# A change to a kernel

A Trainium2 kernel in raw Bass. Each change is traced through the code before it is run; then its result is given, and at the end why.

## The inputs

From the reference program:

~~~python
D_MODEL = 1024
BATCH = 1
SEQ = 1024
DEPTH = 1
HEAD_DIM = 64
CONV_WIDTH = D_MODEL // 2
CONV_K = 3
N_Q_HEADS = (D_MODEL // 2) // HEAD_DIM
N_KV_HEADS = 2
Q_PER_KV = N_Q_HEADS // N_KV_HEADS
ATTN_WIDTH = N_Q_HEADS * HEAD_DIM
KV_WIDTH = N_KV_HEADS * HEAD_DIM
MIX_WIDTH = CONV_WIDTH + ATTN_WIDTH
IN_WIDTH = 3 * CONV_WIDTH + ATTN_WIDTH + 2 * KV_WIDTH
WINDOW = 128
BLOCK = 128
N_BUCKETS = 32
MAX_DISTANCE = 128
N_EXPERTS = 32
TOP_K = 4
D_FF = D_MODEL
SWIGLU_LIMIT = 7.0
SWIGLU_ALPHA = 1.702
MOE_BLOCK = 128
EPS = 1e-5
kernel_name = "hymba_conv_swa_sink_t5_moe_block"
_drawn_inputs = setup_inputs
def setup_inputs(seed: int = 0) -> dict:
    key = jax.random.key(seed)
    ks = jax.random.split(key, 20)
    f32 = jnp.float32
    nrm = lambda k, shape, s: jax.random.normal(k, shape, f32) * s
    return {
        "x": nrm(ks[0], (BATCH, SEQ, D_MODEL), 1.0),
        "norm_mix": 1.0 + nrm(ks[1], (DEPTH, D_MODEL), 0.02),
        "w_in": nrm(ks[2], (DEPTH, D_MODEL, IN_WIDTH), D_MODEL ** -0.5),
        "b_in": nrm(ks[3], (DEPTH, IN_WIDTH), 0.02),
        "conv_w": nrm(ks[4], (DEPTH, CONV_K, CONV_WIDTH), CONV_K ** -0.5),
        "q_norm": 1.0 + nrm(ks[5], (DEPTH, HEAD_DIM), 0.02),
        "k_norm": 1.0 + nrm(ks[6], (DEPTH, HEAD_DIM), 0.02),
        "sinks": nrm(ks[7], (DEPTH, N_Q_HEADS), 1.0),
        "rel_bias": nrm(ks[8], (N_BUCKETS, N_Q_HEADS), 0.1),
        "out_norm_conv": 1.0 + nrm(ks[9], (DEPTH, CONV_WIDTH), 0.02),
        "out_norm_attn": 1.0 + nrm(ks[10], (DEPTH, ATTN_WIDTH), 0.02),
        "w_out": nrm(ks[11], (DEPTH, MIX_WIDTH, D_MODEL), MIX_WIDTH ** -0.5),
        "b_out": nrm(ks[12], (DEPTH, D_MODEL), 0.02),
        "norm_ffn": 1.0 + nrm(ks[13], (DEPTH, D_MODEL), 0.02),
        "w_router": nrm(ks[14], (DEPTH, D_MODEL, N_EXPERTS), D_MODEL ** -0.5),
        "b_router": nrm(ks[15], (DEPTH, N_EXPERTS), 0.01),
        "w1": nrm(ks[16], (DEPTH, N_EXPERTS, D_MODEL, 2 * D_FF), D_MODEL ** -0.5),
        "b1": nrm(ks[17], (DEPTH, N_EXPERTS, 2 * D_FF), 0.02),
        "w2": nrm(ks[18], (DEPTH, N_EXPERTS, D_FF, D_MODEL), D_FF ** -0.5),
        "b2": nrm(ks[19], (DEPTH, N_EXPERTS, D_MODEL), 0.02),
    }
def setup_inputs(seed=0):
    import zlib
    import numpy as np
    out = dict(_drawn_inputs(seed))
    spreads = {}
    factors = {'sinks': 5.325, 'b1': 6.852, 'b2': 7.921}
    for name, (base, spread) in spreads.items():
        noise = np.random.default_rng([zlib.crc32(name.encode()), seed]).standard_normal(out[name].shape)
        drawn = base * np.exp(spread * noise) if base else spread * noise
        out[name] = __import__('jax').numpy.asarray(drawn.astype(out[name].dtype))
    for name, factor in factors.items():
        out[name] = (out[name] * factor).astype(out[name].dtype)
    return out
~~~

## The kernel

This version passes the check below. Parts that the changes do not touch are left out, as marked.

~~~python
from contextlib import ExitStack
import numpy as np
import concourse.bass as bass
from concourse import mybir
ALU = mybir.AluOpType
ACT = mybir.ActivationFunctionType
F32 = mybir.dt.float32
BF16 = mybir.dt.bfloat16
I32 = mybir.dt.int32
U32 = mybir.dt.uint32
AX_X = mybir.AxisListType.X
P = 128
D = 1024
S = 1024
NB = S // P
KD = D // P
CW = 512
CC = CW // P
HD = 64
NH = 8
HALF = NH // 2
NKV = 2
AW = NH * HD
KVW = NKV * HD
# ... lines 25 to 28 left out
NE = 32
# ... lines 30 to 40 left out
PW = 256
# ... lines 42 to 46 left out
C_ID, C_TRI, C_IOTA, C_ONES, C_E, C_PART, C_TOK, C_HOT = 0, 128, 256, 512, 640, 672, 673, 721
# ... lines 48 to 74 left out
    def __init__(self, sem, unit=1, credit=0):
        self.sem, self.unit, self.credit = sem, unit, credit
# ... lines 77 to 79 left out
class Steps:
    def __init__(self, sem, per):
        self.sem, self.per, self.n = sem, per, 0
    def did(self, ins):
        ins.then_inc(self.sem, 1)
        self.n += 1
    def value(self, t):
        return t * self.per + self.n
# ... lines 88 to 91 left out
def head_of(s):
    return HALF * (s // HALF) + 2 * (s % 2) + s % HALF // 2
def mixer(nc, x_rows, out_rows, h2_rows, rel_rows, norm_mix, w_in, b_in, conv_w, q_norm, k_norm, sinks,
          rel_bias, out_norm_conv, out_norm_attn, w_out, b_out, norm_ffn, w_router, b_router, const,
          cst, tri_b, ones_b, picked, gates, before):
    ident = cst[:, C_ID:C_ID + P]
    with ExitStack() as ctx:
        def sb(name, shape, dt=F32):
            return ctx.enter_context(nc.sbuf_tensor(name, shape, dt))
        def ps(name, shape):
            return ctx.enter_context(nc.psum_tensor(name, shape, F32))
        all_sems = []
        def sem(name):
            all_sems.append(ctx.enter_context(nc.semaphore(name)))
            return all_sems[-1]
        credited = []
        def event(name, unit=1, credit=0):
            e = Event(sem(name), unit, credit)
            if credit:
                credited.append(e)
            return e
        w_in_sb = sb("w_in_sb", [P, KD, IN_W])
        w_out_sb = sb("w_out_sb", [P, KD, D])
        w_router_sb = sb("w_router_sb", [P, KD, NE])
        norm_ffn_row = sb("norm_ffn_row", [P, D])
# ... lines 117 to 121 left out
        attn_g_col = vectors[:, 36:40]
        q_norm_col = vectors[:, 40:41]
        k_norm_col = vectors[:, 41:42]
        b_qkv_row = sb("b_qkv_row", [P, AW + 2 * KVW])
        b_out_row = sb("b_out_row", [P, D])
        b_router_row = sb("b_router_row", [P, NE])
        q_scale_col = sb("q_scale_col", [P, 1])
        sink_row = sb("sink_row", [P, NH])
        rel_bias_sb = sb("rel_bias_sb", [NBUCKET, NH])
        rel_bias_slots = sb("rel_bias_slots", [NBUCKET, NH])
        sink_slots = sb("sink_slots", [P, NH])
        minus_half = sb("minus_half", [P, NH + NKV])
        bias_prev = sb("bias_prev", [P, NH, P])
        bias_all = sb("bias_all", [P, NH, 2 * P])
        x_in = sb("x_in", [P, D])
        x_res = sb("x_res", [P, D])
        junk = sb("junk", [P, D])
        xn = sb("xn", [P, D])
        hT = sb("hT", [P, KD, P])
        qk = sb("qk", [P, AW + KVW])
        qk_sq = sb("qk_sq", [P, AW + KVW])
        qn = sb("qn", [P, AW])
        kn = sb("kn", [P, NKV, 2, HD])
        qT = sb("qT", [P, NH // 2, P])
        kT = sb("kT", [P, NKV, 2, P])
        v_keys = sb("v_keys", [P, 2, KVW])
        conv_u = sb("conv_u", [P, 2, P])
        conv_x = sb("conv_x", [P, CC, P + 2])
        conv_t = sb("conv_t", [P, 3, P])
        conv_y = sb("conv_y", [P, CC, P])
# ... lines 152 to 159 stand in the diff
        h2T = sb("h2T", [P, KD, P])
        small = sb("small", [P, 160])
        rel_const = x1[:, 0:2 * REL_W + P]
        vector_rows = h2[0:42, 0:P]
        rel_row = h2T[:].rearrange("p k q -> p (k q)")[0:NH, 0:REL_W]
        best_i = sb("best_i", [P, 8], U32)
        hot = sb("hot", [P, TOP_K, NE])
        hot_g = sb("hot_g", [P, TOP_K, NE])
# ... lines 168 to 171 left out
        ss_x, ms_x, rstd_x = cols(1), cols(1), cols(1)
        ss_qk, ms_qk, rstd_qk = cols(NH + NKV), cols(NH + NKV), cols(NH + NKV)
        top, neg_top, sink_gap, sink_exp = cols(NH), cols(NH), cols(NH), cols(NH)
        row_sum, denom, rdenom = cols(NH), cols(NH), cols(NH)
        ss_ca, ms_ca, rstd_ca = cols(2), cols(2), cols(2)
        ss_f, ms_f, rstd_f = cols(1), cols(1), cols(1)
# ... lines 178 to 181 left out
        conv_ss = sb("conv_ss", [P, P])
        ps_q = ps("ps_q", [P, 512])
        ps_kv = ps("ps_kv", [P, 512])
        ps_c = ps("ps_c", [P, 2, 512])
        ps_s = ps("ps_s", [P, 2048])
# ... lines 187 to 192 stand in the diff
        qkv_w_loaded = [sem(f"qkv_w_loaded{i}") for i in range(2)]
        conv_w_loaded = [sem(f"conv_w_loaded{c}") for c in range(CC)]
        out_w_loaded = sem("out_w_loaded")
# ... lines 196 to 207 left out
        x_squared = event("x_squared")
# ... lines 209 to 216 left out
        v_ready = event("v_ready")
# ... lines 218 to 222 left out
        conv_done = [event(f"conv_done{c}") for c in range(CC)]
        u_ready = [event(f"u_ready{c}") for c in range(CC)]
        conv_out = [event(f"conv_out{c}", 1, 1) for c in range(CC)]
        conv_squared = event("conv_squared")
        conv_scaled = event("conv_scaled")
        conv_summed = event("conv_summed")
        qk_turned = event("qk_turned")
        k_shifted = event("k_shifted")
        qT_ready = event("qT_ready")
        scored = [event(f"scored_{i}") for i in ("first", "second")]
# ... lines 233 to 246 stand in the diff
        res_loaded = event("res_loaded", 16)
        res_biased = event("res_biased")
        conv_mixed = event("conv_mixed")
        attn_mixed = event("attn_mixed")
        x1_ready = event("x1_ready", 1, 1)
        x1_squared = event("x1_squared")
# ... lines 253 to 259 left out
        conv_joined = event("conv_joined")
        routed = event("routed")
        logits_read = event("logits_read", 1, 1)
# ... lines 263 to 269 stand in the diff
        ctx.callback(clear_sems, nc, all_sems)
        block = ctx.enter_context(nc.Block())
        early = [
            (rel_const, const[:, C_HOT:C_W]),
            (rel_bias_sb[:], rel_bias),
            (sink_row[:], sinks[0].partition_broadcast(P)),
            (cst[:], const[:, 0:C_HOT]),
            (vector_rows[0:8, :], norm_mix.rearrange("o (k p) -> (o k) p", p=P)),
# ... lines 278 to 284 stand in the diff
            (vector_rows[41:42, HD:P], k_norm),
        ]
        late = [
# ... lines 288 to 293 left out
        def wait(eng, e, t):
            eng.wait_ge(e.sem, e.of(t))
        @block.sync
        def _(sp):
            w_rows = w_in[0].rearrange("(k p) n -> p k n", p=P)
            sp.dma_start(x_in[:], x_rows[0:P, :]).then_inc(x_loaded.sem, 16)
            for dst, src in early:
                sp.dma_start(dst, src).then_inc(early_loaded, 16)
            for i in range(2):
                part = slice(i * KD // 2, (i + 1) * KD // 2)
                sp.dma_start(w_in_sb[:, part, QKV0:IN_W], w_rows[:, part, QKV0:IN_W]).then_inc(qkv_w_loaded[i], 16)
            sp.dma_start(b_qkv_row[:], b_in[0, QKV0:IN_W].partition_broadcast(P)).then_inc(qkv_b_loaded, 16)
            sp.wait_ge(rel_made, 1)
            sp.dma_start(rel_rows, rel_row).then_inc(rel_stored, 16)
            def load_conv_w(c):
                for j in range(3):
                    first = j * CW + c * P
                    sp.dma_start(w_in_sb[:, :, first:first + P], w_rows[:, :, first:first + P]).then_inc(conv_w_loaded[c], 16)
            load_conv_w(0)
            sp.wait_ge(rel_stored, 16)
            slanted = bass.AP(tensor=rel_rows.tensor, offset=0, ap=[[1, P], [REL_W, NH], [1, 2 * P]])
            sp.dma_start(probs[:], slanted).then_inc(bias_loaded, 16)
            for c in range(1, CC):
# ... lines 317 to 323 stand in the diff
            def load_residual(t):
                wait(sp, x1_ready, t - 1)
                sp.dma_start(x_res[:], x_rows[bass.ds(t * P, P), :]).then_inc(res_loaded.sem, 16)
            with sp.Fori(0, NB - 1) as t:
# ... lines 328 to 331 left out
        def _(pool):
# ... lines 333 to 336 left out
            nc.gpsimd.memset(v_keys[:], 0.0).then_inc(cleared, 1)
# ... lines 338 to 341 left out
            def rsqrt(mean, t, src, dst, done):
                wait(pool, mean, t)
                nc.gpsimd.tensor_tensor(dst, src, minus_half[:, 0:src.shape[1]], ALU.pow).then_inc(done.sem, 1)
# ... lines 345 to 348 left out
            def add_taps_pool(t, c):
# ... lines 350 to 354 left out
                pool.wait_ge(pstep.sem, pstep.value(t))
                pstep.did(nc.gpsimd.tensor_tensor(conv_t[:, 1, :], conv_t[:, 2, :], conv_t[:, 1, :], ALU.add))
                pool.wait_ge(pstep.sem, pstep.value(t))
                nc.gpsimd.tensor_tensor(conv_t[:, 2, :], conv_t[:, 1, :], conv_t[:, 0, :], ALU.add).then_inc(tapped[c].sem, 1)
            def one_block(t, more, first=False):
# ... lines 360 to 362 left out
                if first:
                    wait(pool, biased[1], t)
                    nc.gpsimd.tensor_tensor(bias_all[:, :, 0:P], bias_prev[:],
                                            cst[:, C_ONES:C_ONES + P].unsqueeze(1).broadcast_to([P, NH, P]),
                                            ALU.mult).then_inc(bias_switched, 1)
                add_taps_pool(t, 3)
                for i in range(CC):
                    wait(pool, conv_out[i], t)
                wait(pool, conv_mixed, t - 1)
                nc.gpsimd.tensor_tensor(conv_s[:], conv_y[:], conv_g_col.unsqueeze(2).broadcast_to([P, CC, P]),
# ... lines 373 to 384 left out
                one_block(t, True)
            one_block(NB - 1, False)
        @block.scalar
        def _(act):
            def prepare(n):
                wait(act, x_loaded, n)
                nc.scalar.activation(junk[:], x_in[:], ACT.Square, accum_out=ss_x).then_inc(x_squared.sem, 1)
                wait(act, x_rstd, n)
                nc.scalar.activation(xn[:], x_in[:], ACT.Copy, scale=rstd_x).then_inc(x_normed.sem, 1)
            def square_qk(n):
                wait(act, qk_ready, n)
                nc.scalar.activation(qk_sq[:], qk[:], ACT.Square).then_inc(qk_squared.sem, 1)
            def add_u_bias(t, c):
                wait(act, conv_done[c], t)
                if c < 2:
                    wait(act, conv_out[c + 2], t - 1)
                else:
# ... lines 402 to 407 stand in the diff
            square_qk(0)
            act.wait_ge(scale_made, 1)
# ... lines 410 to 416 stand in the diff
                nc.scalar.activation(kT[:, :, 1, :], ps_s[:, 512:512 + 2 * P].rearrange("p (v k) -> p v k", v=2),
# ... lines 418 to 437 stand in the diff
                wait(act, h2_ready, t)
                act.dma_start(h2_rows[bass.ds(t * P, P), :], h2[:]).then_inc(stored.sem, 16)
                for i in range(2):
                    wait(act, h2_turned[i], t)
                    nc.scalar.copy(h2T[:, 4 * i:4 * i + 4, :], ps_s[:, 512 * i:512 * i + 512].rearrange(
# ... lines 443 to 448 left out
                nc.scalar.activation(exp4, best[:, 0:TOP_K], ACT.Exp, bias=neg_best,
                                     accum_out=sum4).then_inc(best_exped.sem, 1)
# ... lines 451 to 455 left out
        def _(dve):
            def mean(ss, ms, width):
                return nc.vector.tensor_scalar(ms, ss, 1.0 / width, EPS, ALU.mult, ALU.add)
            def x_to_mean(n):
                wait(dve, x_squared, n)
                mean(ss_x, ms_x, D).then_inc(x_mean.sem, 1)
# ... lines 462 to 467 left out
            def read_qkv(n):
# ... lines 469 to 473 left out
                nc.vector.tensor_copy(v_keys[:, 0, :], v_keys[:, 1, :]).then_inc(v_shifted.sem, 1)
                wait(dve, v_shifted, n)
                nc.vector.tensor_tensor(v_keys[:, 1, :], ps_kv[:, KVW:2 * KVW], b_qkv_row[:, AW + KVW:],
                                        ALU.add).then_inc(v_ready.sem, 1)
            def norm_qk(n):
# ... lines 479 to 482 left out
                mean(ss_qk, ms_qk, HD).then_inc(qk_mean.sem, 1)
# ... lines 484 to 492 left out
            def gate_input(t, c):
                wait(dve, conv_done[c], t)
                wait(dve, u_ready[c], t)
                nc.vector.scalar_tensor_tensor(out=conv_x[:, c, 2:], in0=ps_c[:, c % 2, P:2 * P],
                                               scalar=b_in_col[:, CC + c:CC + c + 1], in1=conv_u[:, c % 2, :],
                                               op0=ALU.add, op1=ALU.mult).then_inc(gated[c].sem, 1)
            def add_taps(t, c):
                wait(dve, gated[c], t)
                then_wait(t, nc.vector.tensor_scalar(conv_t[:, 0, :], conv_x[:, c, 2:], conv_w_col[:, 2, c:c + 1],
                                                     None, ALU.mult))
                then_wait(t, nc.vector.scalar_tensor_tensor(
                    out=conv_t[:, 1, :], in0=conv_x[:, c, 1:P + 1], scalar=conv_w_col[:, 1, c:c + 1],
                    in1=conv_t[:, 0, :], op0=ALU.mult, op1=ALU.add))
                nc.vector.scalar_tensor_tensor(
                    out=conv_t[:, 2, :], in0=conv_x[:, c, 0:P], scalar=conv_w_col[:, 0, c:c + 1],
                    in1=conv_t[:, 1, :], op0=ALU.mult, op1=ALU.add).then_inc(tapped[c].sem, 1)
            def gate_output(t, c):
                wait(dve, tapped[c], t)
                nc.vector.scalar_tensor_tensor(out=conv_y[:, c, :], in0=ps_c[:, c % 2, 0:P], scalar=b_in_col[:, c:c + 1],
                                               in1=conv_t[:, 2, :], op0=ALU.add, op1=ALU.mult).then_inc(conv_out[c].sem, 1)
            def then_wait(t, ins):
                vstep.did(ins)
                dve.wait_ge(vstep.sem, vstep.value(t))
            def add_bias(t, i):
                part = slice(i * HALF, (i + 1) * HALF)
                nc.vector.tensor_tensor(probs[:, part, :], ps_heads[:, part, :], bias_all[:, part, :],
                                        ALU.add).then_inc(biased[i].sem, 1)
            def find_top(t, i):
                part = slice(i * HALF, (i + 1) * HALF)
                then_wait(t, nc.vector.tensor_tensor(top[:, part], denom[:, part], sink_slots[:, part], ALU.max))
# ... lines 523 to 528 stand in the diff
            nc.vector.tensor_copy(sink_slots[:].rearrange("p (g b a) -> p g b a", g=2, b=2),
                                  sink_row[:].rearrange("p (g a b) -> p g b a", g=2, b=2)).then_inc(slots_made, 1)
            nc.vector.tensor_copy(rel_bias_slots[:].rearrange("p (g b a) -> p g b a", g=2, b=2),
                                  rel_bias_sb[:].rearrange("p (g a b) -> p g b a", g=2, b=2)).then_inc(slots_made, 1)
            dve.wait_ge(rel_summed, 1)
            nc.vector.tensor_tensor(rel_row, ps_s[0:NH, 0:REL_W], rel_const[0:NH, REL_W:2 * REL_W],
                                    ALU.add).then_inc(rel_made, 1)
            dve.wait_ge(vectors_turned, 1)
            nc.vector.tensor_copy(vectors[:], ps_s[:, 512:554]).then_inc(vectors_ready, 1)
# ... lines 538 to 544 left out
            nc.vector.tensor_copy(bias_prev[:], ps_heads[:, :, 0:P]).then_inc(bias_flipped, 1)
            nc.vector.tensor_copy(bias_all[:, :, P:2 * P], ps_heads[:, :, P:2 * P]).then_inc(bias_flipped, 1)
            dve.wait_ge(bias_flipped, 2)
            nc.vector.tensor_copy(tri_b[:], cst[:, C_TRI:C_TRI + P])
            nc.vector.tensor_copy(ones_b[:], cst[:, C_ONES:C_ONES + P])
# ... lines 550 to 605 stand in the diff
                wait(dve, conv_mixed, t)
                wait(dve, ca_rstd, t)
                wait(dve, res_biased, t)
                wait(dve, stored, t - 1)
                dve.wait_ge(late_loaded, all_late)
                then_wait(t, nc.vector.scalar_tensor_tensor(out=x1[:], in0=ps_s[:, 0:D], scalar=rstd_ca[:, 0:1],
                                                            in1=x_res[:], op0=ALU.mult, op1=ALU.add))
                wait(dve, attn_mixed, t)
                nc.vector.scalar_tensor_tensor(out=x1[:], in0=ps_s[:, D:2 * D], scalar=rstd_ca[:, 1:2],
                                               in1=x1[:], op0=ALU.mult, op1=ALU.add).then_inc(x1_ready.sem, 1)
                if more:
                    read_hT(t + 1, 1)
                wait(dve, x1_squared, t)
                mean(ss_f, ms_f, D).then_inc(f_mean.sem, 1)
                wait(dve, f_rstd, t)
                nc.vector.scalar_tensor_tensor(out=h2[:], in0=x1[:], scalar=rstd_f, in1=norm_ffn_row[:],
# ... lines 622 to 642 left out
                then_wait(t, nc.vector.reciprocal(rsum4, sum4))
                then_wait(t, nc.vector.tensor_scalar(gate4, exp4, rsum4, None, ALU.mult))
                then_wait(t, nc.vector.tensor_tensor(hot_g[:], hot[:], gate4.unsqueeze(2).broadcast_to([P, TOP_K, NE]),
# ... lines 646 to 654 left out
        def _(pe):
# ... lines 656 to 659 left out
            def project_q(n):
                for k in range(KD):
# ... lines 662 to 664 left out
                    pe.matmul(ps_q[:], hT[:, k, :], w_in_sb[:, k, QKV0:QKV0 + AW], start=(k == 0), stop=(k == KD - 1))
            def project_kv(n, ks=range(KD)):
                for k in ks:
                    last = pe.matmul(ps_kv[:, 0:2 * KVW], hT[:, k, :], w_in_sb[:, k, QKV0 + AW:IN_W],
# ... lines 669 to 671 left out
            def route_quarters(t):
                for r in range(2):
                    wait(pe, h2T_ready[r], t)
                    for g in range(4):
                        k = 4 * r + g
                        last = pe.matmul(ps_parts[g * NE:(g + 1) * NE, :], w_router_sb[:, k, :], h2T[:, k, :],
                                         start=(r == 0), stop=(r == 1), tile_position=(0, g * NE))
                last.then_inc(parts_routed.sem, 1)
            def project_conv(t, c, parts=range(3)):
                pe.wait_ge(conv_w_loaded[c], 48)
                for j in parts:
                    for k in range(KD):
                        first = j * CW + c * P
                        last = pe.matmul(ps_c[:, c % 2, j * P:(j + 1) * P], w_in_sb[:, k, first:first + P],
# ... lines 686 to 706 stand in the diff
                      start=True, stop=True).then_inc(rel_summed, 1)
            pe.transpose(ps_s[:, 512:554], vector_rows, ident[0:42, 0:42]).then_inc(vectors_turned, 1)
            wait(pe, x_normed, 0)
# ... lines 710 to 715 left out
            for i in range(4):
                last = pe.matmul(ps_s[:, i * 512:(i + 1) * 512], rel_const[:, 2 * REL_W:], probs[:, 2 * i:2 * i + 2, :].rearrange(
                    "p h k -> p (h k)"), start=True, stop=True)
# ... lines 719 to 725 stand in the diff
                    pe.transpose(ps_s[:, i * P:(i + 1) * P], qn[:, i * P:(i + 1) * P], ident)
                for i in range(NKV):
# ... lines 728 to 735 stand in the diff
                    h = head_of(s)
                    a = HD * (h % 2)
                    last = pe.matmul(ps_heads[:, s, :], qT[a:a + HD, h // 2, :],
                                     kT[a:a + HD, h // (NH // NKV), :, :].rearrange("p j k -> p (j k)"),
# ... lines 740 to 781 stand in the diff
                    project_q(t + 1)
                wait(pe, h2_ready, t)
                for i in range(2):
                    for k in range(4 * i, 4 * i + 4):
                        last = pe.transpose(ps_s[:, k * P:(k + 1) * P], h2[:, k * P:(k + 1) * P], ident)
# ... lines 787 to 794 left out
                last = pe.matmul(ps_route, route_parts[:], cst[:, C_STACK:C_STACK + NE], start=True, stop=True)
# ... lines 796 to 799 left out
def experts(nc, h2_rows, out_rows, w1, b1, w2, b2, cst, tri_b, ones_b, picked, gates, before):
    ident = cst[:, C_ID:C_ID + P]
    ones = cst[:, C_ONES:C_ONES + P]
# ... lines 803 to 806 left out
    with ExitStack() as ctx:
        def sb(name, shape, dt=F32):
            return ctx.enter_context(nc.sbuf_tensor(name, shape, dt))
        def ps(name, shape):
            return ctx.enter_context(nc.psum_tensor(name, shape, F32))
        def sem(name):
            return ctx.enter_context(nc.semaphore(name))
        credited = []
        def event(name, unit=1, credit=0):
            e = Event(sem(name), unit, credit)
            if credit:
                credited.append(e)
            return e
        def wait(eng, e, t):
            eng.wait_ge(e.sem, e.of(t))
# ... lines 822 to 870 left out
        ended, started, first, held, size, past = (sb(n, [P, 1]) for n in ("ended", "started", "first", "held", "size", "past"))
# ... lines 872 to 889 left out
        rstep = Steps(sem("routing_step"), 0)
# ... lines 891 to 955 left out
        def _(sp):
            def load_pieces(i, e):
                w, first = (w1, 2 * i * PW) if 2 * i < P1 else (w2, (2 * i - P1) * PW)
                src = w[0, e, :, first:first + 2 * PW].rearrange("o (k p) f -> p (o k) f", p=P)
                sp.dma_start(w_slot[:, i, :, :], src).then_inc(w_loaded[i].sem, 16)
            sp.wait_ge(pool_moved.sem, 32)
            sp.wait_ge(rows_moved.sem, 16)
            wide, narrow_jobs = job_counts(sp)
            with sp.If(wide > 0):
                with sp.Fori(0, wide) as q:
                    e = expert_of(sp, q)
                    for i in range(LOADS):
                        wait(sp, w_used[i], q - 1)
                        load_pieces(i, bass.ds(e, 1))
            with sp.If(narrow_jobs > 0):
                with sp.Fori(0, narrow_jobs) as t:
                    q = t + wide
                    e = expert_of(sp, q)
                    for i in range(LOADS):
                        wait(sp, w_used[i], q - 1)
                        load_pieces(i, bass.ds(e, 1))
                        if i == W1_LOADS - 1:
                            wait(sp, hid_read[W1_LOADS - 1], t - 1)
                            src = b1[0, bass.ds(e, 1), :].rearrange("o f -> (o f)")
                            sp.dma_start(b1_row[:], src.partition_broadcast(P)).then_inc(b1_loaded.sem, 16)
                    wait(sp, out_read[1], t - 1)
                    src = b2[0, bass.ds(e, 1), :].rearrange("o f -> (o f)")
                    sp.dma_start(b2_row[:], src.partition_broadcast(P)).then_inc(b2_loaded.sem, 16)
        @block.gpsimd
        def _(pool):
            pool.dma_start(y_rows[0:NE, 0, :], b1[0, :, 0:D]).then_inc(pool_moved.sem, 16)
            pool.dma_start(y_rows[0:NE, 1, :], b1[0, :, D:2 * D]).then_inc(rows_moved.sem, 16)
# ... lines 988 to 1006 left out
            def get(done, i, n):
                nc.gpsimd.indirect_dma_start(
                    out=x_got[0:n, i, :], out_offset=None, in_=h2_rows,
                    in_offset=bass.IndirectOffsetOnAxis(ap=idx_next[0:n, i:i + 1], axis=0)).then_inc(done.sem, 16)
# ... lines 1011 to 1052 left out
        def _(act):
            nc.scalar.copy(iota_b[:], cst[:, C_IOTA:C_IOTA + CAP]).then_inc(counters_copied, 1)
            nc.scalar.copy(entry[:, :, 0], cst[:, C_TOK:C_TOK + NB]).then_inc(counters_copied, 1)
            nc.scalar.copy(entry[:, :, 1], cst[:, C_TOK + NB:C_TOK + 2 * NB]).then_inc(counters_copied, 1)
            for bank in ps_flat:
                nc.scalar.activation(bank, cst[:, 0:2 * CAP], ACT.Copy, scale=0.0).then_inc(units_cleared, 1)
            act.wait_ge(biases_read, 3)
            def wide_job(q):
# ... lines 1061 to 1068 left out
                for p in range(P1, PIECES):
                    wait(act, unit_done[p], q)
                    for u in range(2):
                        m = 2 * (p - P1) + u
                        last = nc.scalar.activation(yT[:, m, :], ps_unit[p % RING][:, u, :], ACT.Identity,
                                                    bias=b2_cur[:, m:m + 1])
# ... lines 1075 to 1092 left out
        def _(dve):
            v = nc.vector
            def then_wait(ins):
                rstep.did(ins)
                dve.wait_ge(rstep.sem, rstep.n)
# ... lines 1098 to 1105 left out
            def read_list(t):
# ... lines 1107 to 1112 left out
                v.tensor_reduce(gate_next[:], list_sb[:, :, 2:5], AX_X, ALU.add).then_inc(gate_summed.sem, 1)
            then_wait(v.scalar_tensor_tensor(out=token[:], in0=cst[:, C_TOK:C_TOK + NB], scalar=32.0,
# ... lines 1115 to 1123 left out
            then_wait(v.tensor_scalar(limits[:, 0, :], cst[:, C_IOTA:C_IOTA + last_size], float(SIZE_STEP), float(SIZES[0]),
                                      ALU.mult, ALU.add))
            then_wait(v.tensor_scalar(marks[:], cst[:, C_IOTA:C_IOTA + len(SIZES)], float(P),
# ... lines 1127 to 1140 left out
            then_wait(v.tensor_scalar(first[:], started[:], job, -float(CAP), ALU.subtract, ALU.mult))
            then_wait(v.scalar_tensor_tensor(out=junk_e[:, 2, :], in0=cst[:, C_E:C_E + NE], scalar=ended[:], in1=counts[:],
                                             op0=ALU.is_equal, op1=ALU.mult, accum_out=held[:]))
            then_wait(v.tensor_scalar(past[:], ended[:], NE - 0.5, 4096.0, ALU.is_gt, ALU.mult))
            then_wait(v.scalar_tensor_tensor(out=limits[:, 1, :], in0=limits[:, 0, :], scalar=first[:],
                                             in1=held[:].broadcast_to([P, last_size]), op0=ALU.add, op1=ALU.is_lt,
                                             accum_out=size[:]))
# ... lines 1148 to 1153 left out
            v.tensor_copy(fields[:, 2:3], first[:]).then_inc(fields_cast, 1)
            then_wait(v.tensor_tensor(other[:], counts[:].unsqueeze(1).broadcast_to([P, NB, NE]), rank[:], ALU.subtract))
            then_wait(v.tensor_tensor(other[:], other[:], token[:].unsqueeze(2).broadcast_to([P, NB, NE]), ALU.add))
# ... lines 1157 to 1162 left out
            v.tensor_scalar(order[:], cst[:, C_IOTA:C_IOTA + P], order_rank[:], None, ALU.is_equal).then_inc(order_ready, 1)
# ... lines 1164 to 1203 left out
            turned = ps_flat[0].rearrange("p (j u e) -> p j u e", u=2, e=NE)
            b1_units = b1T[:].rearrange("p (j u) e -> p j u e", u=2)
            v.tensor_copy(b1_units[:, :, 0, :], turned[:, :, 0, :]).then_inc(biases_read, 1)
            v.tensor_scalar(b1_units[:, :, 1, :], turned[:, :, 1, :], 1.0, None, ALU.add).then_inc(biases_read, 1)
# ... lines 1208 to 1244 left out
            def read_narrow_list(t):
# ... lines 1246 to 1250 left out
                v.tensor_reduce(gate_next[:, 0:1], list_sb[:, 0, 2:5], AX_X, ALU.add).then_inc(gate_summed.sem, 1)
# ... lines 1252 to 1313 left out
        def _(pe):
# ... lines 1315 to 1330 left out
            def piece(q, p, n):
# ... lines 1332 to 1335 left out
                first = p % 2 * PW
# ... lines 1337 to 1401 left out
            def biases():
                pe.wait_ge(pool_moved.sem, 32)
                pe.wait_ge(rows_moved.sem, 16)
                for m in range(2 * P1):
                    first = (m // 2) * PW + m % 2
# ... lines 1407 to 1443 left out
def program(nc, x, norm_mix, w_in, b_in, conv_w, q_norm, k_norm, sinks, rel_bias, out_norm_conv,
# ... lines 1445 to 1449 left out
    with ExitStack() as ctx:
        cst = ctx.enter_context(nc.sbuf_tensor("cst", [P, C_HOT], F32))
# ... lines 1452 to 1455 left out
        before = ctx.enter_context(nc.sbuf_tensor("before", [P, NB + 1, NE], BF16))
# ... lines 1457 to 1480 left out
~~~

## The check

Each version is built for the chip and then run in the instruction-level simulator with its race detector on. The run must end, and the outputs must be finite and agree with the reference within bounds. A version can fail by a data race, a semaphore race, a deadlock, NaN or inf, wrong values, a read of memory that it has not written, or a refusal by the build. The simulator fills memory that was never written with NaN and refuses most reads of bytes that still belong to an earlier tile.

## Change 1, to the kernel above

~~~diff
--- before.py
+++ after.py
@@ -152,8 +152,10 @@
         conv_sq = sb("conv_sq", [P, CC, P])
         conv_s = sb("conv_s", [P, CC, P])
         probs = sb("probs", [P, NH, 2 * P])
-        pT = sb("pT", [P, 2, 2 * P])
-        attn = sb("attn", [P, AW])
+        pT = sb("pT", [P, 2, 2, HALF * P])
+        diag = sb("diag", [P, NH, P])
+        attn_sq = sb("attn_sq", [P, CC, P])
+        attn_ss = sb("attn_ss", [P, P])
         attnT = sb("attnT", [P, CC, P])
         x1 = sb("x1", [P, D])
         h2 = sb("h2", [P, D])
@@ -187,6 +189,7 @@
         ps_heads = ps_s[:].rearrange("p (h k) -> p h k", h=NH)
         ps_route = ps_s[:, 1024:1024 + NE]
         ps_parts = ps_s[:, 1536:1536 + P]
+        ps_turned = [[ps_q[:], ps_kv[:]], [ps_s[:, 1024:1536], ps_s[:, 1536:2048]]]
         early_loaded = sem("early_loaded")
         late_loaded = sem("late_loaded")
         qkv_b_loaded = sem("qkv_b_loaded")
@@ -233,14 +236,14 @@
         biased = [event(f"biased_{i}") for i in ("first", "second")]
         bias_switched = sem("bias_switched")
         neg_ready = [event(f"neg_ready_{i}") for i in ("first", "second")]
-        exped = [event(f"exped{h}") for h in range(NH)]
-        sink_exped = event("sink_exped")
-        p_turned = [event(f"p_turned{h}") for h in range(NH)]
-        pT_ready = [event(f"pT_ready{h}") for h in range(NH)]
-        av_done = [event(f"av_done{h}", 1, 1) for h in range(NH)]
-        attn_ready = event("attn_ready")
+        exped = [event(f"exped_{i}") for i in ("first", "second")]
+        diag_ready = [event(f"diag_ready_{i}") for i in ("first", "second")]
+        p_turned = [[event(f"p_turned_{i}{j}") for j in range(2)] for i in ("first", "second")]
+        pT_ready = [[event(f"pT_ready_{i}{j}") for j in range(2)] for i in ("first", "second")]
+        av_done = event("av_done")
         attn_squared = event("attn_squared")
-        attn_turned = event("attn_turned")
+        attn_joined = event("attn_joined")
+        attn_summed = event("attn_summed")
         attnT_ready = event("attnT_ready")
         ca_mean = event("conv_attn_mean")
         ca_rstd = event("conv_attn_rstd")
@@ -263,7 +266,7 @@
         stored = event("rows_stored", 32, 1)
         best_ready = event("best_ready")
         best_exped = event("best_exped")
-        vstep = Steps(sem("vector_step"), 21)
+        vstep = Steps(sem("vector_step"), 24)
         pstep = Steps(sem("pool_step"), 8)
         gated = [event(f"gated{c}") for c in range(CC)]
         tapped = [event(f"tapped{c}") for c in range(CC)]
@@ -278,7 +281,8 @@
             (vector_rows[8:20, :], b_in[:, 0:QKV0].rearrange("o (k p) -> (o k) p", p=P)),
             (vector_rows[20:32, :], conv_w.rearrange("o j (c p) -> (o j c) p", p=P)),
             (vector_rows[32:36, :], out_norm_conv.rearrange("o (k p) -> (o k) p", p=P)),
-            (vector_rows[36:40, :], out_norm_attn.rearrange("o (k p) -> (o k) p", p=P)),
+            (vector_rows[36:40, 0:HD], out_norm_attn[:, 0:AW // 2].rearrange("o (h d) -> (o h) d", d=HD)),
+            (vector_rows[36:40, HD:P], out_norm_attn[:, AW // 2:AW].rearrange("o (h d) -> (o h) d", d=HD)),
             (vector_rows[40:41, 0:HD], q_norm),
             (vector_rows[40:41, HD:P], q_norm),
             (vector_rows[41:42, 0:HD], k_norm),
@@ -317,7 +321,11 @@
                 load_conv_w(c)
             for dst, src in late:
                 sp.dma_start(dst, src).then_inc(late_loaded, 16)
-            sp.dma_start(w_out_sb[:], w_out[0].rearrange("(k p) n -> p k n", p=P)).then_inc(out_w_loaded, 16)
+            sp.dma_start(w_out_sb[:, 0:CC, :], w_out[0, 0:CW, :].rearrange("(k p) n -> p k n", p=P)).then_inc(out_w_loaded, 16)
+            for i in range(2):
+                first = CW + i * AW // 2
+                sp.dma_start(w_out_sb[i * HD:(i + 1) * HD, CC:, :],
+                             w_out[0, first:first + AW // 2, :].rearrange("(h d) n -> d h n", d=HD)).then_inc(out_w_loaded, 16)
             def load_block(n, rows):
                 wait(sp, x_normed, n)
                 sp.dma_start(x_in[:], rows).then_inc(x_loaded.sem, 16)
@@ -402,6 +410,14 @@
                     wait(act, conv_out[c - 2], t)
                 nc.scalar.activation(conv_u[:, c % 2, :], ps_c[:, c % 2, 2 * P:3 * P], ACT.Identity,
                                      bias=b_in_col[:, 2 * CC + c:2 * CC + c + 1]).then_inc(u_ready[c].sem, 1)
+            def exp_half(t, i):
+                wait(act, neg_ready[i], t)
+                for h in range(HALF):
+                    s = HALF * i + h
+                    nc.scalar.activation(probs[:, s, :], probs[:, s, :], ACT.Exp, bias=neg_top[:, s:s + 1],
+                                         accum_out=row_sum[:, s:s + 1])
+                part = slice(i * HALF, (i + 1) * HALF)
+                nc.scalar.activation(sink_exp[:, part], sink_gap[:, part], ACT.Exp).then_inc(exped[i].sem, 1)
             prepare(0)
             act.wait_ge(vectors_ready, 1)
             nc.scalar.activation(q_scale_col[:], q_norm_col, ACT.Copy, scale=HD ** -0.5).then_inc(scale_made, 1)
@@ -410,7 +426,6 @@
             act.wait_ge(cleared, 6)
             def one_block(t, more):
                 add_u_bias(t, 0)
-                add_u_bias(t, 1)
                 wait(act, qk_turned, t)
                 nc.scalar.copy(kT[:, :, 0, :], kT[:, :, 1, :]).then_inc(k_shifted.sem, 1)
                 wait(act, k_shifted, t)
@@ -418,20 +433,18 @@
                                      ACT.Copy, scale=k_norm_col)
                 nc.scalar.activation(qT[:].rearrange("p h q -> p (h q)"), ps_s[:, 0:512],
                                      ACT.Copy, scale=q_scale_col[:]).then_inc(qT_ready.sem, 1)
+                add_u_bias(t, 1)
+                exp_half(t, 0)
                 add_u_bias(t, 2)
-                for s in range(NH):
-                    if s % HALF == 0:
-                        wait(act, neg_ready[s // HALF], t)
-                    nc.scalar.activation(probs[:, s, :], probs[:, s, :], ACT.Exp, bias=neg_top[:, s:s + 1],
-                                         accum_out=row_sum[:, s:s + 1]).then_inc(exped[s].sem, 1)
+                exp_half(t, 1)
                 add_u_bias(t, 3)
-                nc.scalar.activation(sink_exp, sink_gap, ACT.Exp).then_inc(sink_exped.sem, 1)
                 wait(act, conv_out[3], t)
                 nc.scalar.activation(conv_sq[:], conv_y[:], ACT.Square).then_inc(conv_squared.sem, 1)
                 if more:
                     prepare(t + 1)
-                wait(act, attn_ready, t)
-                nc.scalar.activation(junk[:, 0:AW], attn[:], ACT.Square, accum_out=ss_ca[:, 1:2]).then_inc(attn_squared.sem, 1)
+                wait(act, av_done, t)
+                nc.scalar.activation(attn_sq[:].rearrange("p c q -> p (c q)"), ps_c[:, 0, :],
+                                     ACT.Square).then_inc(attn_squared.sem, 1)
                 wait(act, x1_ready, t)
                 nc.scalar.activation(junk[:], x1[:], ACT.Square, accum_out=ss_f).then_inc(x1_squared.sem, 1)
                 act.dma_start(out_rows[bass.ds(t * P, P), :], x1[:]).then_inc(stored.sem, 16)
@@ -523,6 +536,17 @@
                 nc.vector.tensor_tensor(sink_gap[:, part], sink_slots[:, part], top[:, part], ALU.subtract)
                 nc.vector.tensor_scalar(neg_top[:, part], top[:, part], -1.0, None,
                                         ALU.mult).then_inc(neg_ready[i].sem, 1)
+            def normalise(t, i):
+                part = slice(i * HALF, (i + 1) * HALF)
+                wait(dve, exped[i], t)
+                then_wait(t, nc.vector.tensor_tensor(denom[:, part], row_sum[:, part], sink_exp[:, part], ALU.add))
+                then_wait(t, nc.vector.reciprocal(rdenom[:, part], denom[:, part]))
+                nc.vector.tensor_tensor(diag[:, part, :], ident.unsqueeze(1).broadcast_to([P, HALF, P]),
+                                        rdenom[:, part].unsqueeze(2).broadcast_to([P, HALF, P]),
+                                        ALU.mult).then_inc(diag_ready[i].sem, 1)
+            def read_turned(t, i, j):
+                wait(dve, p_turned[i][j], t)
+                nc.vector.tensor_copy(pT[:, i, j, :], ps_turned[i][j]).then_inc(pT_ready[i][j].sem, 1)
             dve.wait_ge(cleared, 6)
             x_to_mean(0)
             dve.wait_ge(early_loaded, all_early)
@@ -550,56 +574,50 @@
             def one_block(t, more, first=False):
                 vstep.n = 0
                 then_wait(t, nc.vector.tensor_copy(conv_x[:, :, 0:2], conv_x[:, :, P:P + 2]))
-                for c in range(2):
-                    gate_input(t, c)
-                    add_taps(t, c)
-                    gate_output(t, c)
-                gate_input(t, 2)
+                gate_input(t, 0)
+                add_taps(t, 0)
+                gate_output(t, 0)
+                gate_input(t, 1)
                 wait(dve, scored[0], t)
                 if not first:
                     dve.wait_ge(bias_switched, 1)
-                wait(dve, av_done[NH - 1], t - 1)
                 add_bias(t, 0)
                 wait(dve, biased[0], t)
                 then_wait(t, nc.vector.tensor_reduce(denom[:, 0:HALF], probs[:, 0:HALF, :], AX_X, ALU.max))
                 wait(dve, scored[1], t)
                 add_bias(t, 1)
                 find_top(t, 0)
+                add_taps(t, 1)
+                gate_output(t, 1)
                 wait(dve, biased[1], t)
                 then_wait(t, nc.vector.tensor_reduce(denom[:, HALF:NH], probs[:, HALF:NH, :], AX_X, ALU.max))
                 find_top(t, 1)
+                normalise(t, 0)
+                gate_input(t, 2)
+                normalise(t, 1)
                 gate_output(t, 2)
-                for s in range(NH):
-                    wait(dve, p_turned[s], t)
-                    if s >= 2:
-                        wait(dve, av_done[s - 2], t)
-                    nc.vector.tensor_copy(pT[:, s % 2, :], (ps_q, ps_kv)[s % 2][:, 0:2 * P]).then_inc(pT_ready[s].sem, 1)
-                    if s == 2:
-                        gate_input(t, 3)
-                    elif s == 6:
-                        gate_output(t, 3)
-                wait(dve, sink_exped, t)
-                then_wait(t, nc.vector.tensor_tensor(denom, row_sum, sink_exp, ALU.add))
-                then_wait(t, nc.vector.reciprocal(rdenom.rearrange("p (g a b) -> p g b a", g=2, b=2),
-                                                   denom.rearrange("p (g b a) -> p g b a", g=2, b=2)))
+                gate_input(t, 3)
+                read_turned(t, 0, 0)
+                read_turned(t, 0, 1)
+                gate_output(t, 3)
+                read_turned(t, 1, 0)
+                read_turned(t, 1, 1)
                 if more:
                     x_to_mean(t + 1)
                 wait(dve, conv_squared, t)
                 nc.vector.tensor_reduce(conv_ss[:], conv_sq[:].rearrange("p c q -> p q c"), AX_X,
                                         ALU.add).then_inc(conv_joined.sem, 1)
-                wait(dve, av_done[NH - 1], t)
-                nc.vector.tensor_tensor(attn[:].rearrange("p (h d) -> p h d", d=HD),
-                                        ps_c[:, 0, :].rearrange("p (h d) -> p h d", d=HD),
-                                        rdenom.unsqueeze(2).broadcast_to([P, NH, HD]), ALU.mult).then_inc(attn_ready.sem, 1)
+                wait(dve, av_done, t)
+                nc.vector.tensor_tensor(attnT[:].rearrange("p (a b) q -> p a b q", b=2),
+                                        ps_c[:, 0, :].rearrange("p (a b q) -> p a b q", b=2, q=P),
+                                        attn_g_col.rearrange("p (b a) -> p a b", a=2).unsqueeze(3).broadcast_to([P, 2, 2, P]),
+                                        ALU.mult).then_inc(attnT_ready.sem, 1)
+                wait(dve, attn_squared, t)
+                nc.vector.tensor_reduce(attn_ss[:], attn_sq[:].rearrange("p c q -> p q c"), AX_X,
+                                        ALU.add).then_inc(attn_joined.sem, 1)
+                wait(dve, attn_summed, t)
                 wait(dve, conv_summed, t)
-                nc.vector.tensor_copy(ss_ca[:, 0:1], ps_kv[:, 2 * P:2 * P + 1]).then_inc(vstep.sem, 1)
-                vstep.n += 1
-                wait(dve, attn_turned, t)
-                nc.vector.tensor_tensor(attnT[:], ps_c[:, 1, :].rearrange("p (c q) -> p c q", c=CC),
-                                        attn_g_col.unsqueeze(2).broadcast_to([P, CC, P]),
-                                        ALU.mult).then_inc(attnT_ready.sem, 1)
-                dve.wait_ge(vstep.sem, vstep.value(t))
-                wait(dve, attn_squared, t)
+                then_wait(t, nc.vector.tensor_copy(ss_ca, ps_kv[:, 2 * P:2 * P + 2]))
                 mean(ss_ca, ms_ca, CW).then_inc(ca_mean.sem, 1)
                 if more:
                     read_hT(t + 1, 0)
@@ -686,21 +704,28 @@
                                          hT[:, k, :], start=(k == 0), stop=(k == KD - 1))
                 if parts[-1] == 2:
                     last.then_inc(conv_done[c].sem, 1)
-            def turn_p(t, s):
-                wait(pe, exped[s], t)
-                if s >= 2:
-                    wait(pe, pT_ready[s - 2], t)
+            def turn_p(t, i):
+                wait(pe, diag_ready[i], t)
                 for j in range(2):
-                    last = pe.transpose((ps_q, ps_kv)[s % 2][:, j * P:(j + 1) * P], probs[:, s, j * P:(j + 1) * P], ident)
-                last.then_inc(p_turned[s].sem, 1)
-            def attend(t, s):
-                h = head_of(s)
-                kv = h // (NH // NKV)
-                wait(pe, pT_ready[s], t)
+                    for h in range(HALF):
+                        s = HALF * i + h
+                        last = pe.matmul(ps_turned[i][j][:, h * P:(h + 1) * P], probs[:, s, j * P:(j + 1) * P], diag[:, s, :],
+                                         start=True, stop=True)
+                    last.then_inc(p_turned[i][j].sem, 1)
+            def attend(t):
+                wait(pe, v_ready, t)
+                wait(pe, conv_out[2], t)
                 for j in range(2):
-                    last = pe.matmul(ps_c[:, 0, h * HD:(h + 1) * HD], pT[:, s % 2, j * P:(j + 1) * P],
-                                     v_keys[:, j, kv * HD:(kv + 1) * HD], start=(j == 0), stop=(j == 1))
-                last.then_inc(av_done[s].sem, 1)
+                    for i in range(2):
+                        wait(pe, pT_ready[i][j], t)
+                    for i in range(2):
+                        last = pe.matmul(ps_c[i * HD:(i + 1) * HD, 0, :], v_keys[:, j, i * HD:(i + 1) * HD], pT[:, i, j, :],
+                                         start=(j == 0), stop=(j == 1), tile_position=(0, i * HD))
+                last.then_inc(av_done.sem, 1)
+            def sum_squares(t, joined, ss, i, done):
+                wait(pe, joined, t)
+                pe.matmul(ps_kv[:, 2 * P + i:2 * P + i + 1], ss[:], cst[:, C_ONES:C_ONES + 1],
+                          start=True, stop=True).then_inc(done.sem, 1)
             pe.wait_ge(early_loaded, all_early)
             pe.wait_ge(slots_made, 2)
             pe.matmul(ps_s[0:NH, 0:REL_W], rel_bias_slots[:], rel_const[0:NBUCKET, 0:REL_W],
@@ -719,7 +744,7 @@
             last.then_inc(bias_turned, 1)
             def one_block(t, more):
                 project_conv(t, 0)
-                project_conv(t, 1)
+                project_conv(t, 1, (0,))
                 wait(pe, qk_normed, t)
                 pe.wait_ge(bias_flipped, 2)
                 for i in range(NH // 2):
@@ -728,8 +753,7 @@
                     last = pe.transpose(ps_s[:, 512 + i * P:512 + (i + 1) * P],
                                         kn[:, i, :, :].rearrange("p j d -> p (j d)"), ident)
                 last.then_inc(qk_turned.sem, 1)
-                wait(pe, conv_out[0], t)
-                project_conv(t, 2)
+                project_conv(t, 1, (1, 2))
                 wait(pe, qT_ready, t)
                 wait(pe, logits_read, t - 1)
                 for s in (0, 2, 1, 3, 4, 6, 5, 7):
@@ -740,42 +764,33 @@
                                      start=True, stop=True)
                     if s % HALF == HALF - 1:
                         last.then_inc(scored[s // HALF].sem, 1)
+                wait(pe, conv_out[0], t)
+                project_conv(t, 2)
                 wait(pe, conv_out[1], t)
-                project_conv(t, 3, (0, 1))
-                turn_p(t, 0)
-                project_conv(t, 3, (2,))
-                for s in range(NH):
-                    if s + 1 < NH:
-                        turn_p(t, s + 1)
-                    if s == 0:
-                        wait(pe, conv_out[2], t)
-                        wait(pe, v_ready, t)
-                    attend(t, s)
+                project_conv(t, 3)
+                for i in range(2):
+                    turn_p(t, i)
+                attend(t)
                 wait(pe, conv_scaled, t)
                 wait(pe, biased[1], t)
-                pe.wait_ge(out_w_loaded, 16)
+                pe.wait_ge(out_w_loaded, 48)
                 for n in range(2):
                     for k in range(CC):
                         last = pe.matmul(ps_s[:, n * 512:(n + 1) * 512], conv_s[:, k, :],
                                          w_out_sb[:, k, n * 512:(n + 1) * 512], start=(k == 0), stop=(k == CC - 1))
                     if n == 0:
-                        wait(pe, conv_joined, t)
-                        pe.matmul(ps_kv[:, 2 * P:2 * P + 1], conv_ss[:], cst[:, C_ONES:C_ONES + 1],
-                                  start=True, stop=True).then_inc(conv_summed.sem, 1)
-                        wait(pe, attn_ready, t)
-                        wait(pe, conv_out[3], t)
-                        for c in range(CC):
-                            turned = pe.transpose(ps_c[:, 1, c * P:(c + 1) * P], attn[:, c * P:(c + 1) * P], ident)
-                        turned.then_inc(attn_turned.sem, 1)
+                        sum_squares(t, conv_joined, conv_ss, 0, conv_summed)
                 last.then_inc(conv_mixed.sem, 1)
+                sum_squares(t, attn_joined, attn_ss, 1, attn_summed)
+                wait(pe, attnT_ready, t)
                 if more:
                     wait(pe, x_normed, t + 1)
+                    wait(pe, conv_out[3], t)
                     turn_x(t + 1, 0)
-                wait(pe, attnT_ready, t)
                 for n in range(2):
                     for k in range(CC):
                         last = pe.matmul(ps_s[:, D + n * 512:D + (n + 1) * 512], attnT[:, k, :],
-                                         w_out_sb[:, CC + k, n * 512:(n + 1) * 512], start=(k == 0), stop=(k == CC - 1))
+                                         w_out_sb[:, CC + head_of(k), n * 512:(n + 1) * 512], start=(k == 0), stop=(k == CC - 1))
                 last.then_inc(attn_mixed.sem, 1)
                 if more:
                     turn_x(t + 1, 1)
~~~

### Trace

**1. Hunks in order.**
- Buffers: `pT` becomes [P,2,2,512]; `attn` goes; `diag`, `attn_sq`, `attn_ss` are added.
- `ps_turned`: i=0 uses `ps_q` and `ps_kv`, i=1 uses `ps_s` columns 1024:1536 and 1536:2048.
- Events: per-head `exped`, `p_turned`, `pT_ready` become per half, the last two also per `j`, and per-head `av_done` becomes a single event; `diag_ready`, `attn_joined`, `attn_summed` are added; `sink_exped`, `attn_ready`, `attn_turned` go.
- `vstep` goes from 21 to 24 steps per block.
- Loads: `vector_rows[36:40]` is loaded in two halves; `w_out` is loaded in three DMAs.
- ScalarE: `exp_half`; `add_u_bias(t, 1)` moves; the square now reads `ps_c` bank 0.
- VectorE: `normalise` and `read_turned`; the conv work is reordered; new `attnT` and sums.
- TensorE: `turn_p` multiplies by `diag`; `attend` uses column tiles; `sum_squares`; `w_out_sb` is indexed by `head_of(k)`.

**2. Space and names.** The `pT` row grows from 2 KiB to 8 KiB, `diag` adds 4 KiB, `attn_sq` 2 KiB, `attn_ss` 0.5 KiB, and 2 KiB of `attn` is removed: 12.5 KiB net. `IN_W` and several buffers are in left-out lines, so no total can be formed. Each new event has a producer: `exped` on ScalarE, `diag_ready`, `pT_ready` and `attn_joined` on VectorE, `p_turned`, `av_done` and `attn_summed` on TensorE.

**3. Loads.** `pe.wait_ge(out_w_loaded, 48)` matches three increments of 16. Row 36+h of the norm holds head h in columns 0:64 and head h+4 in 64:128. `w_out_sb[i*HD:(i+1)*HD, CC:, :]` has the same layout. `early` gains one entry; TensorE waits on `all_early`, whose definition is left out.

**4. Head order.** `head_of` over s=0..7 gives 0,2,1,3,4,6,5,7. In `attend`, half i goes to partitions 64i..64i+63, with column blocks of heads 0,2,1,3 (plus 4i). `attnT` multiplies by `attn_g_col.rearrange("p (b a) -> p a b", a=2)`, giving columns 0,2,1,3. The final product uses `CC + head_of(k)`, again 0,2,1,3. These agree. KV head i serves heads 4i..4i+3, matching `v_keys[:, j, i * HD:(i + 1) * HD]`.

**5. `turn_p`.** `lhsT.T @ rhs` gives probs transposed times diag, so each query column is scaled by its `rdenom`. `diag` is indexed by slot s, as are `row_sum`, `sink_exp` and `rdenom`. Slot and head no longer mix there. Each output is 128 columns, and the four blocks fill one 2 KiB bank.

**6. PSUM reuse.** Could `turn_p(t, 1)` overwrite `ps_s` scores still being read? It waits on `diag_ready[1]`, which follows `exped[1]`, `neg_ready[1]` and finally `biased[1]`. That chain closes it. `attend` writes bank 0 of `ps_c` behind `conv_out[2]`, after the c=2 reads. Both row pieces in `attend` use row tile 0 and different column tiles, so separate quadrants; each group's `start` clears only its own quadrants, as the Trainium skill's PSUM page states. The next `project_conv(t+1, 0)` comes after waits on `attnT_ready` and on `attn_joined`, the latter behind `attn_squared`, so both readers of bank 0 have finished.

**7. The two sums in `ps_kv`.** Column 256 comes from `conv_joined`, column 257 from `attn_joined`. VectorE's last earlier read of that bank is `read_turned(t, 0, 1)`, and `attend` on TensorE waited for its `pT_ready[0][1]`. VectorE reads both columns only after `attn_summed` and `conv_summed`. No TensorE write meets that read.

**8. `probs` and `diag` across blocks.** The wait on `av_done[NH - 1]` at t-1 before `add_bias` is gone. VectorE waited for every `p_turned` at t-1 inside `read_turned`, and those fire after the matmuls reading `probs` and `diag`. That covers both buffers. For `pT`, the copies at t come after `av_done` at t-1.

**9. Cycle among engines, block 0.** TensorE does conv 0 and a third of conv 1, then turns q and k. ScalarE does u 0, then `kT` and `qT`, then u 1, whose columns 2P:3P TensorE writes before needing `qT_ready`. VectorE reaches `scored[0]` after `gate_input(t, 1)`. `exp_half(t, 0)` has `neg_ready[0]` before VectorE needs `exped[0]`. `add_u_bias(t, 2)` needs `conv_done[2]`, which is behind `conv_out[0]`. `gate_input(t, 3)` needs `conv_done[3]`, behind `conv_out[1]`. Nothing circular appears within block 0.

**10. The step counter.** `then_wait` increments `vstep.sem` by one and waits for `t * self.per + self.n`; every block resets `vstep.n = 0`. Does a block make exactly 24 steps?

Visible steps before the change:
- the `conv_x` copy: 1;
- `add_taps` for c=0 and 1, two each: 4 (total 5);
- two reductions: 7;
- two `find_top`, one each: 9;
- `denom` and `rdenom`: 11;
- the `ss_ca` copy, through `.then_inc(vstep.sem, 1)` and `vstep.n += 1`: 12;
- `x1`: 13;
- `rsum4`, `gate4`, `hot_g`: 16.

The remainder lies in left-out lines. The passing constant 21 settles it: with fewer than 21 increments, the first wait of block 1, for 22, would never be met; with more, waits in later blocks would pass early and leave same-engine dependencies unordered. So the unprinted lines give 5, and the diff does not touch them.

**11. The delta.** Removed: `denom`, `rdenom` and `ss_ca`, that is 3. Added: `normalise` has two `then_wait` calls (the `diag` product increments `diag_ready` instead), called for i=0 and 1, so 4; `then_wait(t, nc.vector.tensor_copy(ss_ca, ...))`, 1. Total 5. `add_taps` is still called twice, and the reductions and `find_top` keep their number. `read_turned`, `gate_input` and `gate_output` take no step. The block makes 21 - 3 + 5 = 23 steps, while `per` is 24.

**12. Running it.** Block 0: waits for 1..23, each met by its own increment; the semaphore ends at 23. Block 1: the `conv_x` copy raises it to 24 and VectorE waits for 1*24 + 1 = 25. Later increments of `vstep.sem` sit behind that wait on VectorE, and no other printed engine increments it. `vstep` is a plain semaphore without credit. VectorE stops. TensorE then waits on `conv_out[0]` at t=1 before `project_conv(t, 2)`, ScalarE on `neg_ready[0]`, Pool on `gated`. VectorE never reaches a later block.

**13. Weighing.** Data placement, PSUM reuse and cross-engine waits closed on printed lines. The step count does not: 23 increments against a stride of 24 leaves every wait of block 1 short by one, on every schedule. An assertion on the count in unprinted lines would turn this into a build refusal, but none is visible. The forecast is a hang at the first VectorE step of block 1.

Verdict before the run: it deadlocks (chance of passing: 5 in 100).

### Result

The version was refused by the build.

~~~text
AssertionError: ran out of SBUF while allocating tensor h2 (dt.float32[128, 1024]); need 4096B, have 1920B (base=227424, top=229344)
  line 1493, in kernel: program(nc, *args)
  line 1472, in program: mixer(nc, x_rows, out_rows, h2_rows, rel_rows, norm_mix, w_in, b_in, conv_w, q_norm, k_norm, sinks,
  line 161, in mixer: h2 = sb("h2", [P, D])
  line 100, in sb: return ctx.enter_context(nc.sbuf_tensor(name, shape, dt))
~~~

## Trying a fix

The message says `h2` needs 4096 bytes per partition while 1920 remain between base 227424 and top 229344. The change adds 6144 bytes for the larger `pT`, 4096 for `diag`, 2048 for `attn_sq` and 512 for `attn_ss`, and drops 2048 of `attn`: net 12800. `h2T` and more tables still follow, so fitting `h2` alone is not enough. A repair has to return 12800 bytes. `pT` can lie in `h2` and `h2T`, `diag` in `x1`, `attn_ss` in `junk`; those lifetimes are disjoint within a block. VectorE must then wait for `stored` of the previous block before `normalise`, because DMAs read `x1` and `h2`. Steps 10 to 12 found the second fault: 23 steps against `per` 24, which a build that fits would expose.

~~~diff
--- before.py
+++ after.py
@@ -153,8 +153,6 @@
         conv_s = sb("conv_s", [P, CC, P])
         probs = sb("probs", [P, NH, 2 * P])
-        pT = sb("pT", [P, 2, 2, HALF * P])
-        diag = sb("diag", [P, NH, P])
         attn_sq = sb("attn_sq", [P, CC, P])
-        attn_ss = sb("attn_ss", [P, P])
+        attn_ss = junk[:, 0:P]
         attnT = sb("attnT", [P, CC, P])
         x1 = sb("x1", [P, D])
@@ -162,4 +160,6 @@
         h2T = sb("h2T", [P, KD, P])
         small = sb("small", [P, 160])
+        diag = x1[:].rearrange("p (h q) -> p h q", h=NH)
+        pT = [h2[:].rearrange("p (j q) -> p j q", j=2), h2T[:].rearrange("p (j a) q -> p j (a q)", j=2)]
         rel_const = x1[:, 0:2 * REL_W + P]
         vector_rows = h2[0:42, 0:P]
@@ -267,5 +267,5 @@
         best_ready = event("best_ready")
         best_exped = event("best_exped")
-        vstep = Steps(sem("vector_step"), 24)
+        vstep = Steps(sem("vector_step"), 23)
         pstep = Steps(sem("pool_step"), 8)
         gated = [event(f"gated{c}") for c in range(CC)]
@@ -547,5 +547,5 @@
             def read_turned(t, i, j):
                 wait(dve, p_turned[i][j], t)
-                nc.vector.tensor_copy(pT[:, i, j, :], ps_turned[i][j]).then_inc(pT_ready[i][j].sem, 1)
+                nc.vector.tensor_copy(pT[i][:, j, :], ps_turned[i][j]).then_inc(pT_ready[i][j].sem, 1)
             dve.wait_ge(cleared, 6)
             x_to_mean(0)
@@ -593,4 +593,5 @@
                 then_wait(t, nc.vector.tensor_reduce(denom[:, HALF:NH], probs[:, HALF:NH, :], AX_X, ALU.max))
                 find_top(t, 1)
+                wait(dve, stored, t - 1)
                 normalise(t, 0)
                 gate_input(t, 2)
@@ -614,5 +615,5 @@
                                         ALU.mult).then_inc(attnT_ready.sem, 1)
                 wait(dve, attn_squared, t)
-                nc.vector.tensor_reduce(attn_ss[:], attn_sq[:].rearrange("p c q -> p q c"), AX_X,
+                nc.vector.tensor_reduce(attn_ss, attn_sq[:].rearrange("p c q -> p q c"), AX_X,
                                         ALU.add).then_inc(attn_joined.sem, 1)
                 wait(dve, attn_summed, t)
@@ -625,5 +626,4 @@
                 wait(dve, ca_rstd, t)
                 wait(dve, res_biased, t)
-                wait(dve, stored, t - 1)
                 dve.wait_ge(late_loaded, all_late)
                 then_wait(t, nc.vector.scalar_tensor_tensor(out=x1[:], in0=ps_s[:, 0:D], scalar=rstd_ca[:, 0:1],
@@ -720,10 +720,10 @@
                         wait(pe, pT_ready[i][j], t)
                     for i in range(2):
-                        last = pe.matmul(ps_c[i * HD:(i + 1) * HD, 0, :], v_keys[:, j, i * HD:(i + 1) * HD], pT[:, i, j, :],
+                        last = pe.matmul(ps_c[i * HD:(i + 1) * HD, 0, :], v_keys[:, j, i * HD:(i + 1) * HD], pT[i][:, j, :],
                                          start=(j == 0), stop=(j == 1), tile_position=(0, i * HD))
                 last.then_inc(av_done.sem, 1)
             def sum_squares(t, joined, ss, i, done):
                 wait(pe, joined, t)
-                pe.matmul(ps_kv[:, 2 * P + i:2 * P + i + 1], ss[:], cst[:, C_ONES:C_ONES + 1],
+                pe.matmul(ps_kv[:, 2 * P + i:2 * P + i + 1], ss, cst[:, C_ONES:C_ONES + 1],
                           start=True, stop=True).then_inc(done.sem, 1)
             pe.wait_ge(early_loaded, all_early)
@@ -780,5 +780,5 @@
                                          w_out_sb[:, k, n * 512:(n + 1) * 512], start=(k == 0), stop=(k == CC - 1))
                     if n == 0:
-                        sum_squares(t, conv_joined, conv_ss, 0, conv_summed)
+                        sum_squares(t, conv_joined, conv_ss[:], 0, conv_summed)
                 last.then_inc(conv_mixed.sem, 1)
                 sum_squares(t, attn_joined, attn_ss, 1, attn_summed)
~~~

The three views remove 8192 + 4096 + 512 = 12800 bytes, so the total equals that of the passing kernel. `av_done`, `p_turned` and `attn_summed` order the new readers before `h2`, `x1` and `junk` are written again, and the earlier `stored` wait covers the DMAs. With 23 the step waits meet their increments. The risks are a reader of `x1` or `h2T` in a left-out line, and a step count there other than 5. Chance of passing: 72 in 100.

The patched version failed with a data race.

~~~text
PsumBankConflict: PSUM bank conflict (core 0): Activation READ(ps_c) and the earlier DVE READ(ps_c) both use PSUM bank 2, partitions 0-31, and nothing orders them: the earlier instruction is DVE instruction #58 and engine Activation is only synchronized with DVE instructions through #56. Two engines may not access one 2048-byte PSUM bank within the same 32-partition quadrant at the same time, reads included and whether or not their bytes overlap (here partitions 0-127 on DVE and 0-127 on Activation): the bank is one single-ported RAM per partition and the hardware does not arbitrate. On trn2 the NEFF runs to completion and NRT reports TRAINIUM_NC_ERROR_TYPE_PSUM_COLLISION (NRT_EXEC_COMPLETED_WITH_ERR, code 1004), a colliding read can return corrupted data and a colliding Activation or DVE write is mostly dropped; measured for every pairing of a PE write, an Activation read or write and a DVE read or write in one block, clean across quadrants and across banks. Order the two with a semaphore wait, or put them on different banks. (neuron-cc's scheduler fences such pairs, in a pass conco
~~~

### A second try, on top of the first

The allocation fault is gone: the first patch built and ran, and a fault hidden behind it shows. The message, cut at its end, names an Activation read and an earlier DVE read of `ps_c` in one bank with nothing between them. With `attn` removed, both engines read `ps_c[:, 0, :]` directly: ScalarE squares it into `attn_sq`, VectorE scales it into `attnT`. Both wait only for `av_done`, so they can meet. Step 6 ordered both before the next TensorE write, not against each other; the Trainium skill's PSUM page counts two reads in one bank and quadrant as a collision. VectorE already waits for `attn_squared`, but after the product. That wait belongs before it. The other printed `ps_c` reads are ordered by `u_ready` or by `conv_out` through TensorE.

~~~diff
--- before.py
+++ after.py
@@ -610,9 +610,9 @@
                                         ALU.add).then_inc(conv_joined.sem, 1)
                 wait(dve, av_done, t)
+                wait(dve, attn_squared, t)
                 nc.vector.tensor_tensor(attnT[:].rearrange("p (a b) q -> p a b q", b=2),
                                         ps_c[:, 0, :].rearrange("p (a b q) -> p a b q", b=2, q=P),
                                         attn_g_col.rearrange("p (b a) -> p a b", a=2).unsqueeze(3).broadcast_to([P, 2, 2, P]),
                                         ALU.mult).then_inc(attnT_ready.sem, 1)
-                wait(dve, attn_squared, t)
                 nc.vector.tensor_reduce(attn_ss, attn_sq[:].rearrange("p c q -> p q c"), AX_X,
                                         ALU.add).then_inc(attn_joined.sem, 1)
~~~

ScalarE's square completes before VectorE starts the `attnT` product, so the two reads of the bank cannot meet. No cycle arises: the square needs `av_done` and earlier ScalarE work, and the `x_to_mean(t + 1)` and conv outputs behind that work precede the moved wait on VectorE. No step or byte is added. What remains open is the step total of 23, since the run may have stopped in block 0, and accesses in left-out lines. Chance of passing: 77 in 100.

The patched version passed the check.

The runs confirm the space, the stride of 23 and the order on bank 0; no chip run was made. The patch cures all three, giving up two overlaps: `normalise` follows the previous block's stores, and the `attnT` product follows the square. "net 12800" is false: net growth is 10752 B. So "A repair has to return 12800 bytes" is false, since 10752 suffice, and "the total equals that of the passing kernel" is false too: it is 2048 B lower.

## Why change 1 failed

Allocations must fit the partition: the message sets this limit, and the Trainium skill's SBUF page gives about 208 KiB usable. Per partition the change adds net 10752 B (`pT` 6144, `diag` 4096, `attn_sq` 2048, `attn_ss` 512, less `attn` 2048). Without that growth 12672 B are free before `h2`, and the printed allocations from `h2` on take 10400 B, so the earlier kernel had at most 2272 B to spare. The three views share bytes whose uses do not meet.

The build stopped before two more faults. Two engines may not access one PSUM bank in the same quadrant at once, reads included, as the Trainium skill's PSUM page states; before the change ScalarE squared `attn` in SBUF, so VectorE alone read that bank after `av_done`. A wait stride must equal the increments of one block; the old 21 did.

On a chip. The build refuses this version, so no program exists and nothing reaches a chip.

The trace in hindsight. Step 2 went wrong. It put the growth at 12.5 KiB where its own terms give 10.5 KiB, and stopped at "no total can be formed". A sufficient lower bound could be formed: `QKV0:IN_W` spans `AW + 2 * KVW` = 768 columns after 1536, so `w_in_sb` takes 73728 B and `w_out_sb` 32768 B. The printed tensors, with `cst`, reach over 207 KiB through `h2`; the 6304 B printed after it pass 208 KiB clearly.

Step 6 checked `ps_c` bank 0 against TensorE's writes alone, and did not ask what orders its two readers after `av_done` against each other. Step 13 was therefore wrong that PSUM reuse and the cross-engine waits had closed, and its forecast of a hang missed the refusal. In the patched version VectorE waits for `attn_squared` first.

The hang of steps 10 to 13 was never reached, since the build refused the version. The patched version uses the trace's own count, 23, and passed.

To carry over. When a change enlarges or adds SBUF tensors by several KiB in a kernel whose tensors already fill most of a partition, add up the printed allocations as a lower bound, deriving hidden widths from slices, before tracing any run-time fault.
